# A change to a kernel

A Trainium2 kernel in raw Bass. Each change is traced through the code before it is run; then its result is given, and at the end why.

## The inputs

From the reference program:

~~~python
D_MODEL = 1024
BATCH = 1
SEQ = 512
DEPTH = 2
RMS_EPS = 1e-6
HEAD_DIM = 64
A_Q_HEADS = 8
A_KV_HEADS = 2
A_GROUP = A_Q_HEADS // A_KV_HEADS
A_WINDOW = 128
B_HEADS = 8
ATTN_BLOCK = 128
EVEN_IN = (A_Q_HEADS + 2 * A_KV_HEADS + 3 * B_HEADS) * HEAD_DIM + B_HEADS
EVEN_MIX = (A_Q_HEADS + B_HEADS) * HEAD_DIM
C_HEADS = 16
C_HEAD_DIM = 64
C_INNER = C_HEADS * C_HEAD_DIM
C_GROUPS = 2
C_HPG = C_HEADS // C_GROUPS
C_STATE = 128
C_CONV = 4
C_CHUNK = 128
C_CONV_DIM = C_INNER + 2 * C_GROUPS * C_STATE
D_HEADS = 4
D_KEY = D_MODEL // 2
D_VAL = D_MODEL
D_HK = D_KEY // D_HEADS
D_HV = D_VAL // D_HEADS
D_GATE_RANK = 16
D_GATE_NORM = 16.0
D_CHUNK = 64
ODD_IN = C_INNER + C_CONV_DIM + C_HEADS + 2 * D_KEY + D_VAL + D_GATE_RANK + D_VAL
ODD_MIX = C_INNER + D_VAL
MOE_GROUPS = 4
MOE_EPG = 8
MOE_EXPERTS = MOE_GROUPS * MOE_EPG
MOE_TOPK = 2
MOE_FF = 512
MOE_BLOCK = 128
N_EVEN = (DEPTH + 1) // 2
N_ODD = DEPTH // 2
kernel_name = 'hybrid_swa_fox_ssd_gla_hmoe'
~~~

The reference program's inputs, by name, type and shape:

~~~text
x: float32 [1, 512, 1024]
norm_mix: float32 [2, 1024]
norm_moe: float32 [2, 1024]
norm_final: float32 [1024]
even_w_in: float32 [1, 1024, 2312]
even_sinks: float32 [1, 8]
even_forget_bias: float32 [1, 8]
even_w_out: float32 [1, 1024, 1024]
odd_w_in: float32 [1, 1024, 5664]
odd_conv_w: float32 [1, 4, 1536]
odd_conv_b: float32 [1, 1536]
odd_dt_bias: float32 [1, 16]
odd_a_log: float32 [1, 16]
odd_d_skip: float32 [1, 16]
odd_ssd_norm: float32 [1, 1024]
odd_gk_w: float32 [1, 16, 512]
odd_gk_b: float32 [1, 512]
odd_gla_norm: float32 [1, 256]
odd_w_out: float32 [1, 2048, 1024]
moe_w_group: float32 [2, 1024, 4]
moe_b_group: float32 [2, 4]
moe_w_router: float32 [2, 1024, 32]
moe_b_router: float32 [2, 32]
moe_w_gate: float32 [2, 32, 1024, 512]
moe_w_up: float32 [2, 32, 1024, 512]
moe_w_down: float32 [2, 32, 512, 1024]
~~~

## The kernel

This version passes the check below. Parts that the changes do not touch are left out, as marked.

~~~python
from contextlib import ExitStack
import numpy as np
import concourse.bass as bass
from concourse import mybir
from concourse.alu_op_type import AluOpType as ALU
ACT = mybir.ActivationFunctionType
AX = mybir.AxisListType
F32 = mybir.dt.float32
BF16 = mybir.dt.bfloat16
U32 = mybir.dt.uint32
I32 = mybir.dt.int32
P = 128
# ... lines 13 to 15 left out
class Steps:
    def __init__(self, eng, sem):
        self.eng, self.sem, self.count = eng, sem, 0
    def __call__(self, instruction):
        self.count += 1
        instruction.then_inc(self.sem, 1)
        self.eng.wait_ge(self.sem, self.count)
def build(nc, x, norm_mix, norm_moe, norm_final, even_w_in, even_sinks, even_forget_bias, even_w_out,
# ... lines 24 to 26 left out
    T, D = x.shape[1:]
    NT, KC = T // P, D // P
# ... lines 29 to 41 left out
    OVS = 9
    NPARAMS = 19
# ... lines 44 to 50 stand in the diff
    with ctx:
        def sb(name, shape, dt=F32):
            return ctx.enter_context(nc.sbuf_tensor(name, shape, dt))
        made = {}
        def sem(name):
            if name not in made:
                made[name] = ctx.enter_context(nc.semaphore(name))
# ... lines 58 to 63 stand in the diff
        def at(kb, *shape, dt=F32):
            n = int(np.prod(shape))
            a = arena[:, int(kb * 256):int(kb * 256) + n]
            names = "abcd"[:len(shape)]
            if len(shape) == 1:
                return a
            pat = "p (" + " ".join(names) + ") -> p " + " ".join(names)
            return a.rearrange(pat, **{k: v for k, v in zip(names[1:], shape[1:])})
        def unit(n):
            return ring[:, n % RING, :].rearrange("p (c n) -> p c n", c=8)
        ident = sb("ident", [P, P])
        upper = sb("upper", [P, P], BF16)
        ones_b = sb("ones_b", [P, P], BF16)
        dist = sb("dist", [P, 256])
        cmask = sb("cmask", [P, P])
# ... lines 79 to 86 stand in the diff
        fbias = sb("fbias", [8, 1])
        sink8 = sb("sink8", [P, HQ])
        rbias = sb("rbias", [NR, 2])
        dskip = sb("dskip", [P, 16])
        dtb = sb("dtb", [16, 1])
        acol = sb("acol", [16, 1])
# ... lines 93 to 96 left out
        datok = sb("datok", [P, NT, 2, 16])
        endb = sb("endb", [P, 3, 16])
# ... lines 99 to 106 left out
        B = [ctx.enter_context(nc.psum_tensor(f"bank{i}", [P, 512], F32)) for i in range(8)]
        hnT = at(0, 8, 512)
# ... lines 109 to 117 left out
        def loaded(eng, n):
            eng.wait_ge(unit_loaded[n % RING], 16 * (n // RING + 1))
# ... lines 120 to 137 left out
        xin = [at(32, D), at(36, D)]
        xT = [at(40, 8, CAP), at(42, 8, CAP)]
        sg, hb = at(44, 512), at(46, 512)
        hT = [at(48, 4, CAP), at(49, 4, CAP)]
# ... lines 142 to 147 stand in the diff
        em8, ei8 = at(59.375, NT, 8), at(59.5, NT, 8).bitcast(U32)
        gf, rt_dv, rt_gs = at(59.625, NT), at(59.65625, NT), at(59.6875, NT, NG)
# ... lines 150 to 157 left out
        cmp2 = at(67, OVR, E)
        XS, Y = at(16, NT, D), at(32, NT, D)
# ... lines 160 to 169 stand in the diff
        CONV = [8, 9, 10, 11, 0, 1, 2, 3, 4, 5, 6, 7]
        TURNED = [0, 1, 4, 5, 6, 7, 8, 9, 10, 11]
        yT = at(16, 8, 512)
        V = at(32, NT, D)
# ... lines 174 to 180 stand in the diff
        fin_o = at(16, NT, D)
        odec = sb("odec", [P, 4, 8])
        def norm_act(act, k, src, junk):
            for t in range(NT):
                if k == 0:
                    act.wait_ge(x_loaded[t], 16)
                nc.scalar.activation(junk(t), src[:, t, :], ACT.Square,
                                     accum_out=ssq[:, t:t + 1]).then_inc(sem("norm_squares"), 1)
            act.wait_ge(sem("norm_recip"), k + 1)
            nc.scalar.activation(rstd[:, 0:NT], rstd[:, 0:NT], ACT.Sqrt).then_inc(sem("norm_rstd"), 1)
        def norm_dve(dve, step, k, src, dst, dstT, gain, first=False):
# ... lines 192 to 204 left out
                dve.wait_ge(sem("norm_turned"), 8 * k + i + 1)
# ... lines 206 to 210 left out
        def norm_pe(pe, k, rows, strided):
            for i in range(2 * NT):
# ... lines 213 to 216 left out
                for j in range(4):
                    c = 4 * g + j
                    if strided:
                        src = rows[:, t, :].rearrange("p (q c) -> p c q", c=KC)[:, c, :]
                    else:
                        src = rows[:, t, c * P:c * P + P]
                    last = nc.tensor.transpose(B[i % 2][:, j * P:j * P + P], src, ident[:, :])
                last.then_inc(sem("norm_turned"), 1)
# ... lines 225 to 229 left out
        def project(dst, t, w, col, n):
            for c in range(KC):
                last = nc.tensor.matmul(dst, hnT[:, c, t * P:t * P + P], w[:, c, col:col + n],
                                        start=c == 0, stop=c == KC - 1)
            return last
        @block.sync
        def _(sp):
            w_ev = even_w_in[0].rearrange("(p c) n -> p c n", c=8)
            w_od = odd_w_in[0].rearrange("(p c) n -> p c n", c=8)
# ... lines 239 to 255 stand in the diff
                    sp.wait_ge(sem(name), count)
                elif n >= 0:
                    L = 0 if n < OD else 1
                    e, j = divmod(n - MOE[L], 3)
                    sp.wait_ge(sem("down_used") if j == 2 else sem("gate_up_used"), E * L + e + 1)
            def load(n, src, cols=512):
                freed(n - RING)
                sp.dma_start(unit(n)[:, :, 0:cols], src).then_inc(unit_loaded[n % RING], 16)
            for t in range(NT):
                sp.dma_start(h[:, t, :], x[0, t * P:t * P + P, :]).then_inc(x_loaded[t], 16)
            for dst, src in ((gmix, norm_mix), (gmoe, norm_moe)):
                for layer in range(2):
                    sp.dma_start(dst[:, layer, :], src[layer].rearrange("(p c) -> p c", c=8)).then_inc(
# ... lines 269 to 274 left out
            sp.dma_start(xrows.rearrange("(n p) d -> p n d", p=P),
                         zrow.unsqueeze(1).to_broadcast([P, XROWS // P, D])).then_inc(sem("rows_zeroed"), 16)
            sp.dma_start(yrows[E * CAP:, :].rearrange("(n p) d -> p n d", p=P),
                         zrow.unsqueeze(1).to_broadcast([P, OVR * CAP // P, D])).then_inc(sem("rows_zeroed"), 16)
            load(EV_OUT + 1, wo_ev[:, :, 512:1024])
            def expert(L, i, u, first):
                e = 2 * i + u
                base = MOE[L] + 3 * u
                for j, w in enumerate((moe_w_gate, moe_w_up, moe_w_down)):
# ... lines 284 to 288 left out
                    if j == 2:
                        src = w[L, bass.ds(e, 1)].rearrange("a (p c) n -> p (a c n)", c=4)
                    else:
                        src = w[L, bass.ds(e, 1)].rearrange("a (p c) n -> p (a c n)", c=8)
# ... lines 293 to 295 left out
            def moe(L):
# ... lines 297 to 313 left out
                with sp.If(n_over > 0):
                    sp.wait_ge(sem("down_used"), E * (L + 1))
                    with sp.Fori(0, n_over) as b:
# ... lines 317 to 319 left out
                        for j, w in enumerate((moe_w_gate, moe_w_up, moe_w_down)):
                            src = w[L, bass.ds(e, 1)].rearrange("a (p c) n -> p (a c n)", c=4 if j == 2 else 8)
                            sp.dma_start(ring[:, (MOE[L] + j) % RING, :], src).then_inc(sem(f"over{L}_weights"), 16)
# ... lines 323 to 325 left out
            for i, c0 in enumerate(od_cols):
                load(OD + i, w_od[:, :, c0:c0 + 512])
# ... lines 328 to 335 stand in the diff
                sp.dma_start(out[0, t * P:t * P + P, :], fin_o[:, t, :]).then_inc(sem("out_stored"), 16)
            sp.wait_ge(sem("out_stored"), 16 * NT)
        @block.gpsimd
        def _(pool):
            g = nc.gpsimd
            step = Steps(pool, sem("pool_steps"))
            step(g.memset(ident[:, :], 0.0))
# ... lines 343 to 348 stand in the diff
            for m in (tri, upper, ones_b, gmask, ones_f):
# ... lines 350 to 370 left out
            pool.wait_ge(sem("norm_turned"), 8)
# ... lines 372 to 403 left out
            pool.wait_ge(sem("scan_mask"), 1)
# ... lines 405 to 417 stand in the diff
            step(g.memset(m64, 1.0))
            step(g.memset(ATT, 0.0))
            g.memset(m64.rearrange("p (c n) -> p c n", c=8)[:, :, 0:1], 0.0).then_inc(sem("scan_mask"), 1)
# ... lines 421 to 423 left out
            pool.dma_start(h[:, :, :], hsave.rearrange("(t p) d -> p t d", p=P)).then_inc(
                sem("residual_loaded2"), 16)
            moe(1)
            pool.dma_start(fin_g, norm_final.rearrange("(a n) -> a n", a=1).to_broadcast([P, D])).then_inc(
                sem("final_gain"), 16)
        def even_keep(name, bank, copy, done):
            if name[:2] == "qa":
# ... lines 431 to 433 left out
                copy(qpad[kv:kv + 64, 2 * m + 1, :], bank[64:128, :]).then_inc(done, 1)
            elif name == "ka":
                copy(kaT, bank[:, :]).then_inc(done, 1)
            elif name == "va":
                copy(va, bank[:, :].rearrange("p (t n) -> p t n", t=NT)).then_inc(done, 1)
            elif name[:2] in ("qb", "kb"):
                m, dst = int(name[2]), qb if name[0] == "q" else kb
                copy(dst[0:64, 2 * m, :], bank[0:64, :])
                copy(dst[0:64, 2 * m + 1, :], bank[64:128, :]).then_inc(done, 1)
            elif name[:2] == "vb":
                copy(vb[:, int(name[2]), :], bank[:, :]).then_inc(done, 1)
            elif name[:2] == "pt":
                n, m = int(name[2]), int(name[4])
                a = 1 if n == 0 else 0
                copy(PTA[:, 2 * m:2 * m + 2, a:2, :],
                     bank[:, :].rearrange("p (h a q) -> p h a q", h=2, a=2)[:, :, a:2, :]).then_inc(done, 1)
            elif name[:2] == "pv":
                n = int(name[2])
                copy(headsA[:, :, n * P:n * P + P], bank[:, :].rearrange("p (m q) -> p m q", m=4)).then_inc(done, 1)
        @block.scalar
        def _(act):
            s = nc.scalar
            step = Steps(act, sem("act_steps"))
            copy = lambda o, i: s.activation(o, i, ACT.Copy)
            loads = [
                (wf[:, :, :], even_w_in[0].rearrange("(p c) n -> p c n", c=8)[:, :, 2304:2312]),
                (fbias[:, :], even_forget_bias[0].rearrange("(p c) -> p c", c=1)),
                (sink8[:, :], even_sinks[0:1, :].to_broadcast([P, HQ])),
                (prow[CONVW:CONVW + 48, :], odd_conv_w[0].rearrange("j (c p) -> (j c) p", p=P)),
                (prow[CONVB:CONVB + 12, :], odd_conv_b[0].rearrange("(c p) -> c p", p=P)),
                (prow[GKB:GKB + 4, :], odd_gk_b[0].rearrange("(c p) -> c p", p=P)),
# ... lines 465 to 471 stand in the diff
                (rbias[NG:NR, 1:2], moe_b_router[1].rearrange("(p c) -> p c", c=1)),
                (dskip[:, :], odd_d_skip[0:1, :].to_broadcast([P, 16])),
# ... lines 474 to 480 left out
            for dst, src in loads:
                act.dma_start(dst, src, allow_slow_non_contiguous=True).then_inc(sem("params"), 16)
# ... lines 483 to 496 left out
            def window_exp(n):
                k0 = P if n == 0 else 0
                act.wait_ge(sem("a_max"), n + 1)
                for hh in range(HQ):
                    s.activation(SA[:, hh, k0:256], SA[:, hh, k0:256], ACT.Exp,
                                 bias=stat[:, hh // 4, hh % 4:hh % 4 + 1], scale=0.125,
                                 accum_out=ssq[:, hh:hh + 1]).then_inc(sem("a_exp"), 1)
                s.activation(stat[:, 2:4, :], stat[:, 2:4, :], ACT.Exp).then_inc(sem("a_exp"), 1)
# ... lines 505 to 509 left out
            for i in range(4 * HQ + 4):
# ... lines 511 to 518 left out
                if i >= 4:
                    j = i - 4
                    hh, n = divmod(j, 4)
                    act.wait_ge(sem("b_turned"), j + 1)
                    if n == 0 and hh >= 2:
                        act.wait_ge(sem("b_values"), hh - 1)
                    s.activation(PTB[:, hh % 2, 0:n + 1, n * P:n * P + P],
# ... lines 526 to 532 stand in the diff
                             bias=rbias[:, L:L + 1]).then_inc(sem("logits_kept"), 1)
                act.wait_ge(sem("route_args"), L + 1)
                step(s.activation(rt_gs, rt_gs, ACT.Exp))
                s.activation(rt_dv, rt_dv, ACT.Exp).then_inc(sem("route_exps"), 1)
                def silu(i, u):
                    act.wait_ge(sem("gate_up_used"), E * L + 2 * i + u + 1)
                    s.activation(sg[64:128, :], B[0][0:64, :], ACT.Silu).then_inc(sem("gated"), 1)
                def y_store(i, u):
                    act.wait_ge(sem("down_used"), E * L + 2 * i + u + 1)
                    s.activation(ysb[u], B[4 + u][:, :], ACT.Copy).then_inc(sem("y_kept"), 1)
# ... lines 543 to 558 left out
                with act.If(n_over > 0):
                    with act.Fori(0, n_over) as b:
                        act.wait_ge(sem(f"over{L}_steps"), OVS * b + 3)
                        s.activation(sg[64:128, :], B[0][0:64, :], ACT.Silu).then_inc(sem(f"over{L}_steps"), 1)
                        act.wait_ge(sem(f"over{L}_steps"), OVS * b + 8)
                        act.wait_ge(sem("y0_stored"), 32 * (E // 2) * (L + 1))
                        s.activation(ysb[0], B[4][:, :], ACT.Copy).then_inc(sem(f"over{L}_steps"), 1)
# ... lines 566 to 574 left out
            s.activation(pcol[:, 0:74], B[7][:, 0:74], ACT.Copy).then_inc(sem("pcol_kept"), 1)
# ... lines 576 to 578 left out
            step(s.activation(dtx[0:16], B[4][0:16, :], ACT.Identity, bias=dtb[:, 0:1]))
            step(s.activation(dt2[0:16], dtx[0:16], ACT.Abs))
# ... lines 581 to 587 stand in the diff
                             scale=pcol[:, CONVW + 36 + ch:CONVW + 37 + ch]).then_inc(sem("conv_first"), 1)
                act.wait_ge(sem("conv_summed"), j + 1)
                if j < 2:
                    dst = BT[:, j, :]
                elif j < 4:
                    dst = CT[:, j - 2, :]
                else:
                    dst = cso[j % 2]
# ... lines 596 to 621 stand in the diff
                    act.wait_ge(sem("gate_keys"), d)
                step(s.activation(g1, B[4 + d % 2][:, :], ACT.Identity, bias=pcol[:, GKB + d:GKB + d + 1]))
                step(s.activation(g2, g1, ACT.Abs))
                step(s.activation(g2, g2, ACT.Exp, scale=-1.0))
# ... lines 626 to 629 left out
                s.activation(gke, g1, ACT.Exp, scale=1.0 / 16).then_inc(sem("gla_exps"), 1)
            for i in range(0, 8, 2):
                act.wait_ge(sem("v_products"), i + 1)
                half, t = divmod(i, NT)
                copy(V[:, t, half * 512:half * 512 + 512], B[4 + i % 4][:, :]).then_inc(sem("v_kept_act"), 1)
            for t in range(NT):
                act.wait_ge(sem("o_products"), t + 1)
                act.wait_ge(sem("gla_states"), min(2 * t + 2, 7))
                for d in range(4):
                    src = B[2 * (t % 2) + d // 2][:, (d % 2) * 256:(d % 2) * 256 + 256]
# ... lines 640 to 643 left out
                for a in range(2):
                    copy(O[:, t, a * 512:a * 512 + 512], B[2 * (t % 2) + a][:, :]).then_inc(sem("o_kept"), 1)
# ... lines 646 to 657 left out
        def _(dve):
            v = nc.vector
            step = Steps(dve, sem("dve_steps"))
            copy = v.tensor_copy
# ... lines 662 to 714 left out
            for i in range(4 * HQ + 2):
                if i < 4 * HQ:
                    n, bank = i % 4, B[2 + i % 4]
# ... lines 718 to 729 left out
                if i >= 9 and (i - 9) % 8 == 4 or i == 4 * HQ + 1:
# ... lines 731 to 747 stand in the diff
                step(v.memset(gp, -BIG))
                step(copy(gp[:, :, 0:NG], lg[:, :, 0:NG]))
# ... lines 750 to 752 left out
                step(copy(gf, gi8[:, :, 0]))
# ... lines 754 to 762 left out
                v.tensor_tensor(rt_dv, em8[:, :, 1], em8[:, :, 0], ALU.subtract).then_inc(sem("route_args"), 1)
                for k in range(2):
                    step(v.tensor_tensor(onehot[k], bc_out(it32[:, :], NT), bc_in(ef[:, k, :], E), ALU.is_equal))
                v.tensor_tensor(cntb, onehot[0], onehot[1], ALU.add).then_inc(sem("picks"), 1)
# ... lines 767 to 854 left out
            v.tensor_tensor_scan(acsT[0:16], m128[0:16], dt2[0:16], 0.0, ALU.mult, ALU.add).then_inc(sem("decays"), 1)
            for j in range(CH + 2):
                if j < CH:
                    ch, bank, a = CONV[j], B[j % 2], acc[j % 2]
                    dve.wait_ge(sem("conv_first"), j + 1)
                    for back in (1, 2, 3):
                        row = CONVW + 12 * (3 - back) + ch
                        ins = v.scalar_tensor_tensor(out=a[:, back:512], in0=bank[:, 0:512 - back],
# ... lines 863 to 866 left out
                        else:
                            ins.then_inc(sem("conv_summed"), 1)
                if j >= 2:
                    i = TURNED.index(j - 2) if j - 2 in TURNED else None
                    if i is not None:
                        dve.wait_ge(sem("conv_turned"), i + 1)
                        src = B[2 + i % 2][:, :].rearrange("p (t n) -> p t n", t=NT)
                        dst = Btok[:, :, i, :] if i < 2 else XS[:, :, (i - 2) * P:(i - 2) * P + P]
                        copy(dst, src).then_inc(sem("conv_tkept"), 1)
# ... lines 876 to 882 left out
            dve.wait_ge(sem("conv_tkept"), 10)
            def seg_args(c):
                if c:
# ... lines 886 to 904 stand in the diff
                return row.rearrange("p (h n) -> p h n", n=64)
            for c in range(NT):
                seg_args(c)
                xc = heads_of(XS[:, c, :])
                step(v.tensor_tensor(heads_of(Y[:, c, :]), xc, bc_in(dskip[:, :], 64), ALU.mult))
                step(v.tensor_tensor(xc, xc, bc_in(datok[:, c, 0, :], 64), ALU.mult))
                dve.wait_ge(sem("chunk_exps"), c + 1)
                v.tensor_tensor(heads_of(xdec), xc, bc_in(endb[:, 2, :], 64), ALU.mult).then_inc(sem("x_decayed"), 1)
                if c < NT - 1:
                    dve.wait_ge(sem("state_products"), c + 1)
                    for g in range(2):
                        pg = prev[:, g * 512:g * 512 + 512]
                        if c == 0:
                            ins = copy(pg, B[2 + g][:, :])
                        else:
                            step(v.tensor_tensor(heads_of(pg), heads_of(pg), bc_in(endb[:, 0, 8 * g:8 * g + 8], 64),
                                                 ALU.mult))
                            ins = v.tensor_tensor(pg, pg, B[2 + g][:, :], ALU.add)
                    ins.then_inc(sem("states_kept"), 1)
                dve.wait_ge(sem("ydiag"), c + 1)
                for g in range(2):
                    yc = Y[:, c, g * 512:g * 512 + 512]
                    if c:
                        step(v.tensor_tensor(heads_of(tmp), heads_of(B[g][:, :]),
# ... lines 929 to 939 stand in the diff
            for d in range(4):
                dve.wait_ge(sem("gla_log"), d + 1)
                step(v.scalar_tensor_tensor(out=g1, in0=g1, scalar=0.0, in1=g2, op0=ALU.min, op1=ALU.subtract))
                step(v.tensor_tensor_scan(g3, m64, g1, 0.0, ALU.mult, ALU.add))
                ends = g3.rearrange("p (c n) -> p c n", n=64)[:, :, 63]
                v.tensor_tensor(g1.rearrange("p (c n) -> p c n", n=64), bc_in(ends, 64),
                                g3.rearrange("p (c n) -> p c n", n=64), ALU.subtract).then_inc(sem("gla_sums"), 1)
# ... lines 947 to 959 left out
                copy(KTOK[:, :, d * P:d * P + P],
                     B[1][:, :].rearrange("p (t n) -> p t n", t=NT)).then_inc(sem("k_turned_kept"), 1)
            for i in range(1, 8, 2):
# ... lines 963 to 968 stand in the diff
                    src = B[4 + d // 2][:, (d % 2) * 256:(d % 2) * 256 + 256]
                    if c == 0:
                        ins = copy(ST[:, d, :], src)
                    else:
# ... lines 973 to 979 stand in the diff
            dve.wait_ge(sem("o_rstd"), 1)
            dve.wait_ge(sem("o_kept"), 8)
            for i in range(8):
                half, t = divmod(i, NT)
# ... lines 984 to 990 left out
            for i in range(2 * NT):
                t, g = i // 2, i % 2
                dve.wait_ge(sem("o_turned"), i + 1)
# ... lines 994 to 1001 stand in the diff
            dve.wait_ge(sem("norm_rows"), 6 * NT)
# ... lines 1003 to 1005 left out
        def _(pe):
            mm, turn = nc.tensor.matmul, nc.tensor.transpose
# ... lines 1008 to 1026 left out
            for j, name in enumerate(JOBS):
                bank = job_bank(j)
# ... lines 1029 to 1087 left out
            for i in range(4 * HQ + 3):
                if i < 4 * HQ:
                    hh, n = divmod(i, 4)
# ... lines 1091 to 1107 left out
            for j in range(8):
                half, t = divmod(j, NT)
# ... lines 1110 to 1112 left out
                    pe.wait_ge(sem("mixer_added"), j - 3)
# ... lines 1114 to 1116 left out
                last.then_inc(sem("out_products"), 1)
# ... lines 1118 to 1212 left out
            moe(0)
# ... lines 1214 to 1220 stand in the diff
                    n = OD_BC + j // 4
                    if j % 4 == 0:
                        loaded(pe, n)
                    if j >= 2:
                        pe.wait_ge(sem("conv_summed"), j - 1)
                    project_T(B[j % 2][:, :], unit(n), (j % 4) * P, P).then_inc(sem("conv_products"), 1)
                if j >= 1 and j - 1 in TURNED:
                    i = TURNED.index(j - 1)
                    pe.wait_ge(sem("conv_out"), j)
                    if i >= 2:
                        pe.wait_ge(sem("conv_tkept"), i - 1)
                    src = BT[:, i, :] if i < 2 else cso[(j - 1) % 2]
# ... lines 1233 to 1235 left out
            pe.wait_ge(sem("decays"), 1)
            for t in range(NT):
                turn(B[5][:, t * 32:t * 32 + 16], dtx[0:16, t * P:t * P + P], ident[0:16, 0:16])
                last = turn(B[5][:, t * 32 + 16:t * 32 + 32], acsT[0:16, t * P:t * P + P], ident[0:16, 0:16])
            last.then_inc(sem("decays_turned"), 1)
            for g in range(2):
                for c in range(NT):
                    last = mm(B[6 + g][:, c * P:c * P + P], BT[:, g, c * P:c * P + P], CT[:, g, c * P:c * P + P],
# ... lines 1244 to 1259 stand in the diff
                    pe.wait_ge(sem("y_summed"), 2 * c)
                    for g in range(2):
                        mm(B[g][:, :], CT[:, g, c * P:c * P + P], prev[:, g * 512:g * 512 + 512], start=True, stop=True)
                if c < NT - 1:
                    for g in range(2):
                        last = mm(B[2 + g][:, :], Btok[:, c, g, :], xdec[:, g * 512:g * 512 + 512],
                                  start=True, stop=True)
                    last.then_inc(sem("state_products"), 1)
                pe.wait_ge(sem("mt_ready"), 4 * c + 4)
                for hh in range(16):
# ... lines 1270 to 1290 stand in the diff
                if d < 4:
# ... lines 1292 to 1297 left out
                    project_T(B[q][:, :], unit(OD_Q), d * P, P).then_inc(sem("gla_products"), 1)
                    project_T(B[q + 1][:, :], unit(OD_K), d * P, P).then_inc(sem("gla_products"), 1)
# ... lines 1300 to 1311 left out
            for i in range(8):
                half, t = divmod(i, NT)
# ... lines 1314 to 1316 left out
                    pe.wait_ge(sem("v_kept_act") if i % 2 == 0 else sem("v_kept_dve"), (i - 4) // 2 + 1)
# ... lines 1318 to 1320 left out
            pe.wait_ge(sem("v_kept_act"), 4)
            pe.wait_ge(sem("v_kept_dve"), 4)
            for t in range(NT):
# ... lines 1324 to 1330 left out
                for j in range(2):
# ... lines 1332 to 1340 left out
                    if c < 7:
                        for d in range(4):
                            last = mm(B[4 + d // 2][:, (d % 2) * 256:(d % 2) * 256 + 256],
# ... lines 1344 to 1350 stand in the diff
                    loaded(pe, OD_R + half)
                if i >= 4:
                    pe.wait_ge(sem("r_gate"), i - 3)
                project(B[4 + i % 4][:, :], t, unit(OD_R + half), 0, 512).then_inc(sem("r_products"), 1)
            pe.wait_ge(sem("o_scaled"), 16)
            for i in range(2 * NT):
# ... lines 1357 to 1359 left out
                for j in range(4):
                    c = 4 * g + j
# ... lines 1362 to 1377 stand in the diff
        'odd_gk_w', 'odd_gk_b', 'odd_gla_norm', 'odd_w_out', 'moe_w_group', 'moe_b_group', 'moe_w_router',
# ... lines 1379 to 1395 left out
~~~

## The check

Each version is built for the chip and then run in the instruction-level simulator with its race detector on. The run must end, and the outputs must be finite and agree with the reference within bounds. A version can fail by a data race, a semaphore race, a deadlock, NaN or inf, wrong values, a read of memory that it has not written, or a refusal by the build. The simulator fills memory that was never written with NaN and refuses most reads of bytes that still belong to an earlier tile. The race detector takes semaphore waits and drains, with what follows from them, as order. Queue order serves between TensorE's matmuls and transposes, except in the row-tile case below; on another engine it does not order a compute instruction's write after an earlier compute instruction's read, whatever the distance. It also counts as data races, when nothing orders them, two engines on one PSUM bank and 32-partition quadrant, reads included; two matmuls from different row tiles of one tiling mode into one bank and quadrant; and two Pool instructions in which different Q7 cores both read or both write the same 16 partitions, the cores being counted from each operand's start partition. A wait on an engine's compute instruction covers its earlier compute instructions. Most reads of SBUF or PSUM bytes last written under another tensor's name are refused, padding included.

## Change 1, to the kernel above

~~~diff
--- before.py
+++ after.py
@@ -44,7 +44,8 @@
     EV_IN, EV_OUT = 0, 5
     MOE0 = 7
     OD = MOE0 + 3 * E
-    OD_BC, OD_XS, OD_Z, OD_Q, OD_K, OD_V, OD_R, OD_OUT = OD, OD + 1, OD + 3, OD + 5, OD + 6, OD + 7, OD + 9, OD + 11
+    OD_BC, OD_XS, OD_Z, OD_Q, OD_K, OD_V, OD_R = OD, OD + 1, OD + 3, OD + 5, OD + 6, OD + 7, OD + 11
+    OD_OUT = (OD + 9, OD + 13)
     MOE1 = OD + 15
     MOE = (MOE0, MOE1)
     ctx = ExitStack()
@@ -58,6 +59,7 @@
             return made[name]
         xrows = nc.dram_tensor("xrows", [XROWS, D], F32).ap()
         yrows = nc.dram_tensor("yrows", [XROWS, D], F32).ap()
+        sums_d = nc.dram_tensor("sums_d", [16, T], F32).ap()
         hsave = nc.dram_tensor("hsave", [T, D], F32).ap()
         ring = sb("ring", [P, RING, 8 * 512])
         arena = sb("arena", [P, 104 * 256])
@@ -79,8 +81,7 @@
         tri = sb("tri", [P, P])
         gmask = sb("gmask", [P, P])
         wf = sb("wf", [P, 8, 8])
-        wdg = sb("wdg", [P, 8, 32])
-        prow = sb("prow", [80, P])
+        wdg = sb("wdg", [P, 8, 48])
         pcol = sb("pcol", [P, 80])
         gmix = sb("gmix", [P, 2, 8])
         gmoe = sb("gmoe", [P, 2, 8])
@@ -142,6 +143,7 @@
         ysb = [at(50, 512), at(52, 512)]
         yg = at(54, 8, D)
         wr = at(86, 8, NR)
+        prow = at(87.25, P)[0:80]
         lgT = at(56, 512)
         lg = at(58, NT, NR)
         gp, gm8, gi8 = at(59, NT, 8), at(59.125, NT, 8), at(59.25, NT, 8).bitcast(U32)
@@ -160,10 +162,9 @@
         BT, CT = at(48, 2, 512), at(52, 2, 512)
         Btok, CBT = at(56, NT, 2, P), at(60, 2, NT, P)
         MT = [at(64, 16, P), at(72, 16, P)]
-        acc = [at(64, 512), at(66, 512)]
-        cso = [at(68, 512), at(70, 512)]
-        zt = [at(64, 512), at(66, 512)]
-        seg = [at(80, 4, P), at(82, 4, P)]
+        acc = [at(32, 512), at(34, 512)]
+        cso = [at(36, 512), at(38, 512)]
+        zt = [at(80, 512), at(82, 512)]
         xdec, prev = at(84, D), at(88, D)
         tmp = at(92, 512)
         dtx, dt2, acsT, m128 = at(96, 512), at(98, 512), at(100, 512), at(102, 512)
@@ -174,7 +175,7 @@
         O = V
         QD, ATT, KTOK, ST = at(48, 4, 512), at(56, 4, 512), at(64, NT, 512), at(72, 4, 256)
         g1, g2, g3, gen, gke, gki, gkd = (at(76 + 2 * i, 512) for i in range(7))
-        glrT, gkw, m64 = at(90, 512), at(92, 512), at(94, 512)
+        glrT, gkw, m64 = at(94, 512), at(90, 512), at(92, 512)
         oT = at(56, 8, 512)
         rt = [at(76, 512), at(78, 512)]
         fin_g = at(0, D)
@@ -239,17 +240,18 @@
             wo_ev = even_w_out[0].rearrange("(c p) n -> p c n", p=P)
             wo_od = odd_w_out[0].rearrange("(k c p) n -> k p c n", k=2, p=P)
             ev_cols = [(0, 512), (512, 256), (768, 512), (1280, 512), (1792, 512)]
-            od_cols = [2048, 1024, 1536, 0, 512, 2576, 3088, 3600, 4112, 4640, 5152]
+            od_cols = [2048, 1024, 1536, 0, 512, 2576, 3088, 3600, 4112]
             last_use = {EV_IN: ("job_done", JI["qa3"] + 1), EV_IN + 1: ("job_done", JI["va"] + 1),
                         EV_IN + 2: ("job_done", JI["qb3"] + 1), EV_IN + 3: ("job_done", JI["kb3"] + 1),
                         EV_IN + 4: ("job_done", JI["vb3"] + 1), EV_OUT: ("out_products", 4),
                         EV_OUT + 1: ("out_products", 8),
                         OD_BC: ("conv_products", 4), OD_XS: ("conv_products", 8), OD_XS + 1: ("conv_products", 12),
-                        OD_Z: ("z_products", 4), OD_Z + 1: ("z_products", 8),
+                        OD_Z: ("z_products", 7), OD_Z + 1: ("z_products", 8),
                         OD_Q: ("gla_products", 11), OD_K: ("gla_products", 12),
                         OD_V: ("v_products", 4), OD_V + 1: ("v_products", 8),
                         OD_R: ("r_products", 4), OD_R + 1: ("r_products", 8)}
-            last_use.update({OD_OUT + i: ("out_products", 8 + 4 * (i + 1)) for i in range(4)})
+            last_use.update({OD_OUT[kg] + half: ("out_products", 8 + 8 * kg + 4 * (half + 1))
+                             for kg in range(2) for half in range(2)})
             def freed(n):
                 if n in last_use:
                     name, count = last_use[n]
@@ -328,8 +330,12 @@
                 if i == 0:
                     for t in range(NT):
                         sp.wait_ge(sem(f"gathered{t}"), 32)
-            for i in range(4):
-                load(OD_OUT + i, wo_od[i % 2, :, :, (i // 2) * 512:(i // 2) * 512 + 512])
+            for kg in range(2):
+                if kg == 1:
+                    for half in range(2):
+                        load(OD_R + half, w_od[:, :, 4640 + half * 512:5152 + half * 512])
+                for half in range(2):
+                    load(OD_OUT[kg] + half, wo_od[kg, :, :, half * 512:half * 512 + 512])
             moe(1)
             for t in range(NT):
                 sp.wait_ge(sem("final_rows"), t + 1)
@@ -343,6 +349,7 @@
             step(g.affine_select(out=ident[:, :], in_=ident[:, :], compare_op=ALU.not_equal, fill=1.0, base=0,
                                  pattern=[[-1, P]], channel_multiplier=1))
             g.memset(zrow, 0.0).then_inc(sem("zero_row"), 1)
+            step(g.memset(wdg[:, :, 16:32], 0.0))
             step(g.memset(qpad, 0.0))
             step(g.memset(qb[64:128], 0.0))
             step(g.memset(qb[64:66], 1.0))
@@ -405,13 +412,9 @@
             for q in range(4 * NT):
                 c, qq = divmod(q, 4)
                 pool.wait_ge(sem("seg_exp"), q + 1)
-                if qq == 0:
+                if q == 0:
                     pool.wait_ge(sem("cb_kept"), 2)
-                    if c == 0:
-                        pool.wait_ge(sem("conv_tkept"), 10)
-                    if c >= 2:
-                        pool.wait_ge(sem("ydiag"), c - 1)
-                g.tensor_tensor(MT[c % 2][:, 4 * qq:4 * qq + 4, :], seg[q % 2],
+                g.tensor_tensor(MT[c % 2][:, 4 * qq:4 * qq + 4, :], MT[c % 2][:, 4 * qq:4 * qq + 4, :],
                                 bc_out(CBT[:, qq // 2, c, :], 4), ALU.mult).then_inc(sem("mt_ready"), 1)
             pool.wait_ge(sem("norm_turned"), 32)
             pool.dma_start(gkw[0:16, :], odd_gk_w[0]).then_inc(sem("gk_loaded"), 16)
@@ -465,7 +468,7 @@
                 (prow[SSDN:SSDN + 8, :], odd_ssd_norm[0].rearrange("(c p) -> c p", p=P)),
                 (prow[GLAN:GLAN + 2, :], odd_gla_norm[0].rearrange("(c p) -> c p", p=P)),
                 (wdg[:, :, 0:16], odd_w_in[0].rearrange("(p c) n -> p c n", c=8)[:, :, 2560:2576]),
-                (wdg[:, :, 16:32], odd_w_in[0].rearrange("(p c) n -> p c n", c=8)[:, :, 4624:4640]),
+                (wdg[:, :, 32:48], odd_w_in[0].rearrange("(p c) n -> p c n", c=8)[:, :, 4624:4640]),
                 (rbias[0:NG, 0:1], moe_b_group[0].rearrange("(p c) -> p c", c=1)),
                 (rbias[NG:NR, 0:1], moe_b_router[0].rearrange("(p c) -> p c", c=1)),
                 (rbias[0:NG, 1:2], moe_b_group[1].rearrange("(p c) -> p c", c=1)),
@@ -526,7 +529,7 @@
                                  B[6 + j % 2][:, 0:(n + 1) * P].rearrange("p (c n) -> p c n", c=n + 1),
                                  ACT.Copy).then_inc(sem("b_tkept"), 1)
             def moe(L):
-                act.wait_ge(sem("mixer_added"), 8 * (L + 1))
+                act.wait_ge(sem("mixer_added"), (8, 24)[L])
                 norm_act(act, 1 if L == 0 else 4, h, lambda t: xs[:, t, :])
                 act.wait_ge(sem("logits"), L + 1)
                 s.activation(lgT[0:NR, :], B[2][0:NR, :], ACT.Identity,
@@ -581,7 +584,18 @@
             step(s.activation(dt2[0:16], dt2[0:16], ACT.Exp, scale=-1.0))
             step(s.activation(dt2[0:16], dt2[0:16], ACT.Ln, bias=1.0))
             s.activation(acol[:, :], acol[:, :], ACT.Exp).then_inc(sem("dt_log"), 1)
+            s.activation(glrT[0:16], B[4][32:48, :], ACT.Copy).then_inc(sem("rank_kept"), 1)
+            def spread(c):
+                act.dma_start(MT[c % 2], sums_d[:, c * P:c * P + P].unsqueeze(0).to_broadcast([P, 16, P])).then_inc(
+                    sem(f"spread{c % 2}"), 16)
             for j in range(CH):
+                if j == 1:
+                    act.wait_ge(sem("decays"), 1)
+                    act.dma_start(sums_d, acsT[0:16]).then_inc(sem("sums_saved"), 16)
+                if j == 4:
+                    act.wait_ge(sem("sums_saved"), 16)
+                    spread(0)
+                    spread(1)
                 ch = CONV[j]
                 act.wait_ge(sem("conv_products"), j + 1)
                 s.activation(acc[j % 2], B[j % 2][:, :], ACT.Identity, bias=pcol[:, CONVB + ch:CONVB + ch + 1],
@@ -596,26 +610,28 @@
                     if j >= 6:
                         act.wait_ge(sem("conv_turned"), j - 3)
                 s.activation(dst, acc[j % 2], ACT.Silu).then_inc(sem("conv_out"), 1)
-            for c in range(NT + 1):
-                if c < NT:
-                    for qq in range(4):
-                        q = 4 * c + qq
-                        act.wait_ge(sem("seg_args"), q + 1)
-                        s.activation(seg[q % 2], seg[q % 2], ACT.Exp).then_inc(sem("seg_exp"), 1)
-                    act.wait_ge(sem("chunk_args"), c + 1)
-                    step(s.activation(endb[:, 2, :], endb[:, 2, :], ACT.Exp))
-                    step(s.activation(endb[:, 0, :], endb[:, 0, :], ACT.Exp))
-                    s.activation(endb[:, 1, :], datok[:, c, 1, :], ACT.Exp).then_inc(sem("chunk_exps"), 1)
-            for i in range(8):
-                act.wait_ge(sem("z_products"), i + 1)
-                if i >= 2:
-                    act.wait_ge(sem("z_used"), i - 1)
-                s.activation(zt[i % 2], B[4 + i % 2][:, :], ACT.Silu).then_inc(sem("z_gate"), 1)
+            for c in range(NT):
+                for qq in range(4):
+                    q = 4 * c + qq
+                    act.wait_ge(sem("seg_args"), q + 1)
+                    part = MT[c % 2][:, 4 * qq:4 * qq + 4, :]
+                    s.activation(part, part, ACT.Exp).then_inc(sem("seg_exp"), 1)
+                act.wait_ge(sem("chunk_args"), c + 1)
+                step(s.activation(endb[:, 2, :], endb[:, 2, :], ACT.Exp))
+                step(s.activation(endb[:, 0, :], endb[:, 0, :], ACT.Exp))
+                s.activation(endb[:, 1, :], datok[:, c, 1, :], ACT.Exp).then_inc(sem("chunk_exps"), 1)
+                for half in range(2):
+                    i = 2 * c + half
+                    act.wait_ge(sem("z_products"), i + 1)
+                    if i >= 2:
+                        act.wait_ge(sem("z_used"), i - 1)
+                    s.activation(zt[half], B[4 + half][:, :], ACT.Silu).then_inc(sem("z_gate"), 1)
+                if 1 <= c < NT - 1:
+                    act.wait_ge(sem("ydiag"), c)
+                    spread(c + 1)
+            act.wait_ge(sem("ydiag"), NT)
             act.wait_ge(sem("z_used"), 8)
-            norm_act(act, 3, Y, lambda t: at(64, NT, D)[:, t, :])
-            act.wait_ge(sem("rank_products"), 1)
-            act.wait_ge(sem("norm_turned"), 32)
-            s.activation(glrT[0:16], B[4][0:16, :], ACT.Copy).then_inc(sem("rank_kept"), 1)
+            norm_act(act, 3, Y, lambda t: at(16, NT, D)[:, t, :])
             for d in range(4):
                 act.wait_ge(sem("gla_products"), 3 * d + 1)
                 if d:
@@ -731,17 +747,16 @@
                     pair = (i - 9 - 4) // 8 if i <= 4 * HQ else HQ // 2 - 1
                     dve.wait_ge(sem("b_values"), 2 * pair + 2)
                     copy(headsB[:, pair, :], B[pair % 2][:, :]).then_inc(sem("b_heads"), 1)
-            def add_out(j0, kg):
-                for j in range(8):
-                    half, t = divmod(j, NT)
-                    dve.wait_ge(sem("out_products"), j0 + j + 1 if kg == 1 else j0 + 8 * half + NT + t + 1)
-                    dst = h[:, t, half * 512:half * 512 + 512]
-                    bank = B[2 + j % 4] if kg == 1 else B[j]
-                    v.tensor_tensor(dst, dst, bank[:, :], ALU.add).then_inc(sem("mixer_added"), 1)
+            def add_out(count, j, bank):
+                half, t = divmod(j, NT)
+                dve.wait_ge(sem("out_products"), count)
+                dst = h[:, t, half * 512:half * 512 + 512]
+                v.tensor_tensor(dst, dst, bank[:, :], ALU.add).then_inc(sem("mixer_added"), 1)
             dve.wait_ge(sem("residual_loaded"), 16)
-            add_out(0, 1)
+            for j in range(8):
+                add_out(j + 1, j, B[2 + j % 4])
             def moe(L):
-                dve.wait_ge(sem("mixer_added"), 8 * (L + 1))
+                dve.wait_ge(sem("mixer_added"), (8, 24)[L])
                 norm_dve(dve, step, 1 if L == 0 else 4, h, xs, hnT, gmoe[:, L, :])
                 dve.wait_ge(sem("logits_turned"), L + 1)
                 step(copy(lg, B[3][:, 0:NT * NR].rearrange("p (t e) -> p t e", t=NT)))
@@ -886,19 +901,13 @@
                     dve.wait_ge(sem("chunk_exps"), c)
                     dve.wait_ge(sem("states_kept"), c)
                     dve.wait_ge(sem("y_summed"), 2 * c)
-                for qq in range(4):
-                    q = 4 * c + qq
-                    bank = B[4 + q % 2]
-                    dve.wait_ge(sem("sums_spread"), q + 1)
-                    if q >= 2:
-                        dve.wait_ge(sem("mt_ready"), q - 1)
-                    step(copy(endb[:, 0, 4 * qq:4 * qq + 4],
-                              bank[:, :].rearrange("p (h n) -> p h n", h=4)[:, :, P - 1]))
-                    for j in range(4):
-                        hh = 4 * qq + j
-                        ins = v.tensor_scalar(seg[q % 2][:, j, :], bank[:, j * P:j * P + P],
-                                              datok[:, c, 1, hh:hh + 1], 0.0, ALU.subtract, ALU.min)
-                    ins.then_inc(sem("seg_args"), 1)
+                dve.wait_ge(sem(f"spread{c % 2}"), 16 * (c // 2) + 16)
+                step(copy(endb[:, 0, :], MT[c % 2][:, :, P - 1]))
+                for hh in range(16):
+                    ins = v.tensor_scalar(MT[c % 2][:, hh, :], MT[c % 2][:, hh, :],
+                                          datok[:, c, 1, hh:hh + 1], 0.0, ALU.subtract, ALU.min)
+                    if hh % 4 == 3:
+                        ins.then_inc(sem("seg_args"), 1)
                 v.tensor_tensor(endb[:, 2, :], endb[:, 0, :], datok[:, c, 1, :],
                                 ALU.subtract).then_inc(sem("chunk_args"), 1)
             def heads_of(row):
@@ -929,11 +938,11 @@
                                              bc_in(endb[:, 1, 8 * g:8 * g + 8], 64), ALU.mult))
                         step(v.tensor_tensor(yc, yc, tmp, ALU.add))
                     v.tensor_tensor(yc, yc, B[6 + g][:, :], ALU.add).then_inc(sem("y_summed"), 1)
-            for i in range(8):
-                half, t = divmod(i, NT)
-                dve.wait_ge(sem("z_gate"), i + 1)
-                yc = Y[:, t, half * 512:half * 512 + 512]
-                v.tensor_tensor(yc, yc, zt[i % 2], ALU.mult).then_inc(sem("z_used"), 1)
+                for half in range(2):
+                    dve.wait_ge(sem("y_summed"), 2 * c + half + 1)
+                    dve.wait_ge(sem("z_gate"), 2 * c + half + 1)
+                    yc = Y[:, c, half * 512:half * 512 + 512]
+                    v.tensor_tensor(yc, yc, zt[half], ALU.mult).then_inc(sem("z_used"), 1)
             dve.wait_ge(sem("z_used"), 8)
             norm_dve(dve, step, 3, Y, Y, yT, pcol[:, SSDN:SSDN + 8])
             dve.wait_ge(sem("scan_mask"), 2)
@@ -963,6 +972,7 @@
                 dve.wait_ge(sem("v_products"), i + 1)
                 half, t = divmod(i, NT)
                 copy(V[:, t, half * 512:half * 512 + 512], B[4 + i % 4][:, :]).then_inc(sem("v_kept_dve"), 1)
+            dve.wait_ge(sem("residual_loaded2"), 16)
             for c in range(7):
                 dve.wait_ge(sem("gla_states"), c + 1)
                 for d in range(4):
@@ -973,7 +983,9 @@
                         ins = v.scalar_tensor_tensor(out=ST[:, d, :], in0=ST[:, d, :], scalar=odec[:, d, c:c + 1],
                                                      in1=src, op0=ALU.mult, op1=ALU.add)
                 ins.then_inc(sem("gla_states_kept"), 1)
+                add_out(8 + c + 1, c, B[6 + c % 2])
                 dve.wait_ge(sem("gla_states_kept"), c + 1)
+            add_out(16, 7, B[7])
             dve.wait_ge(sem("o_squares"), 16)
             step(v.tensor_scalar(ssq[:, :], ssq[:, :], 1.0 / 256, EPS, ALU.mult, ALU.add))
             v.reciprocal(rstd[:, :], ssq[:, :]).then_inc(sem("o_recip"), 1)
@@ -994,8 +1006,9 @@
                 v.tensor_tensor(oT[:, 4 * g:4 * g + 4, t * P:t * P + P],
                                 B[i % 2][:, :].rearrange("p (c n) -> p c n", c=4),
                                 bc_in(gla8[:, 4 * g:4 * g + 4], P), ALU.mult).then_inc(sem("o_tkept"), 1)
-            dve.wait_ge(sem("residual_loaded2"), 16)
-            add_out(8, 2)
+            dve.wait_ge(sem("mixer_added"), 16)
+            for j in range(8):
+                add_out(16 + j + 1, j, B[j])
             moe(1)
             norm_dve(dve, step, 5, h, fin_o, None, None)
             dve.wait_ge(sem("final_gain"), 16)
@@ -1214,7 +1227,7 @@
             norm_pe(pe, 2, xs, True)
             turn(B[7][:, 0:74], prow[0:74, :], ident[0:74, 0:74]).then_inc(sem("pcol_turned"), 1)
             for c in range(KC):
-                last = mm(B[4][0:16, :], wdg[:, c, 0:16], hnT[:, c, :], start=c == 0, stop=c == KC - 1)
+                last = mm(B[4][0:48, :], wdg[:, c, :], hnT[:, c, :], start=c == 0, stop=c == KC - 1)
             last.then_inc(sem("dt_products"), 1)
             for j in range(CH + 1):
                 if j < CH:
@@ -1244,16 +1257,14 @@
                               start=True, stop=True)
                 last.then_inc(sem("cb_products"), 1)
             pe.wait_ge(sem("cb_kept"), 2)
+            pe.wait_ge(sem("rank_kept"), 1)
             for c in range(NT):
-                for qq in range(4):
-                    q = 4 * c + qq
-                    if q >= 2:
-                        pe.wait_ge(sem("seg_args"), q - 1)
-                    for j in range(4):
-                        hh = 4 * qq + j
-                        last = mm(B[4 + q % 2][:, j * P:j * P + P], ident[0:16, hh:hh + 1].to_broadcast([16, P]),
-                                  acsT[0:16, c * P:c * P + P], start=True, stop=True)
-                    last.then_inc(sem("sums_spread"), 1)
+                for half in range(2):
+                    if c == 0:
+                        loaded(pe, OD_Z + half)
+                    else:
+                        pe.wait_ge(sem("z_gate"), 2 * c + half - 1)
+                    project(B[4 + half][:, :], c, unit(OD_Z + half), 0, 512).then_inc(sem("z_products"), 1)
                 pe.wait_ge(sem("x_decayed"), c + 1)
                 if c:
                     pe.wait_ge(sem("states_kept"), c)
@@ -1270,21 +1281,9 @@
                     last = mm(B[6 + hh // 8][:, (hh % 8) * 64:(hh % 8) * 64 + 64], MT[c % 2][:, hh, :],
                               XS[:, c, hh * 64:hh * 64 + 64], start=True, stop=True)
                 last.then_inc(sem("ydiag"), 1)
-            pe.wait_ge(sem("seg_args"), 4 * NT)
-            for i in range(8):
-                half, t = divmod(i, NT)
-                if t == 0:
-                    loaded(pe, OD_Z + half)
-                if i >= 2:
-                    pe.wait_ge(sem("z_gate"), i - 1)
-                project(B[4 + i % 2][:, :], t, unit(OD_Z + half), 0, 512).then_inc(sem("z_products"), 1)
             norm_pe(pe, 3, Y, False)
             pe.wait_ge(sem("z_gate"), 8)
-            for c in range(KC):
-                last = mm(B[4][0:16, :], wdg[:, c, 16:32], hnT[:, c, :], start=c == 0, stop=c == KC - 1)
-            last.then_inc(sem("rank_products"), 1)
             pe.wait_ge(sem("gk_loaded"), 16)
-            pe.wait_ge(sem("rank_kept"), 1)
             loaded(pe, OD_Q)
             loaded(pe, OD_K)
             for d in range(5):
@@ -1344,7 +1343,20 @@
                                       KTOK[lo:lo + 64, t, d * P:d * P + P], V[lo:lo + 64, t, d * 256:d * 256 + 256],
                                       start=True, stop=True)
                         last.then_inc(sem("gla_states"), 1)
+                    half, tt = divmod(c, NT)
+                    if tt == 0:
+                        loaded(pe, OD_OUT[0] + half)
+                    if c < 2:
+                        pe.wait_ge(sem("v_kept_act"), 4)
+                        pe.wait_ge(sem("v_kept_dve"), 4)
+                    else:
+                        pe.wait_ge(sem("mixer_added"), 8 + c - 1)
+                    for k in range(KC):
+                        last = mm(B[6 + c % 2][:, :], yT[:, k, tt * P:tt * P + P], unit(OD_OUT[0] + half)[:, k, :],
+                                  start=k == 0, stop=k == KC - 1)
+                    last.then_inc(sem("out_products"), 1)
             pe.wait_ge(sem("gla_states_kept"), 7)
+            pe.wait_ge(sem("mixer_added"), 16)
             for i in range(8):
                 half, t = divmod(i, NT)
                 if t == 0:
@@ -1362,16 +1374,14 @@
                     last = turn(B[i % 2][:, j * P:j * P + P], O[:, t, c * P:c * P + P], ident[:, :])
                 last.then_inc(sem("o_turned"), 1)
             pe.wait_ge(sem("o_tkept"), 8)
-            for half in range(2):
-                for kg in range(2):
-                    n = OD_OUT + 2 * half + kg
-                    loaded(pe, n)
-                    for t in range(NT):
-                        for c in range(KC):
-                            src = (yT, oT)[kg]
-                            last = mm(B[4 * half + t][:, :], src[:, c, t * P:t * P + P], unit(n)[:, c, :],
-                                      start=kg == 0 and c == 0, stop=kg == 1 and c == KC - 1)
-                        last.then_inc(sem("out_products"), 1)
+            for j in range(8):
+                half, t = divmod(j, NT)
+                if t == 0:
+                    loaded(pe, OD_OUT[1] + half)
+                for c in range(KC):
+                    last = mm(B[j][:, :], oT[:, c, t * P:t * P + P], unit(OD_OUT[1] + half)[:, c, :],
+                              start=c == 0, stop=c == KC - 1)
+                last.then_inc(sem("out_products"), 1)
             moe(1)
 _INS = ['x', 'norm_mix', 'norm_moe', 'norm_final', 'even_w_in', 'even_sinks', 'even_forget_bias', 'even_w_out',
         'odd_w_in', 'odd_conv_w', 'odd_conv_b', 'odd_dt_bias', 'odd_a_log', 'odd_d_skip', 'odd_ssd_norm',
~~~

### Trace

1. Hunks in order.
- OD_R moves to OD+11 and OD_OUT becomes the pair (OD+9, OD+13).
- DRAM `sums_d` [16, T] is new.
- `wdg` becomes 48 wide, and `prow` moves into the arena at 87.25.
- acc/cso move to 32..40, zt to 80..84, seg goes.
- glrT, gkw, m64 move to 94, 90, 92.
- SP: last uses of Z and OUT, and the load order.
- Pool: memset of wdg columns 16:32, and in-place MT multiply with waits removed.
- ACT: rank copy, `sums_saved`, `spread0/1`, z gates inside the chunk loop, norm 3 junk at 16..32.
- DVE: arguments in MT, z multiply per chunk, half of the output projection added during the GLA loop.
- PE: M=48 product in B[4], z products per chunk, yT products in B[6]/B[7], oT products in B[0..7].

2. Ring. The SP order is OD..OD+8 from `od_cols` (9 entries), then OD+9, OD+10, then R = OD+11, OD+12, then OD+13, OD+14, and MOE1 = OD+15. PE consumes in the same order. Last uses: z index is 2c+half, so half 0 ends at product 7 and half 1 at 8. OUT gives 12, 16, 20, 24, matching PE's 8 earlier products, 8 for yT and 8 for oT. No load waits on a later unit's use. R columns 4640 and 5152 are the removed entries, and `wo_od[kg, ..., half]` matches yT then oT.

3. wdg. Can unset columns reach the product? Columns 0:16 and 32:48 come by DMA and 16:32 by `step(g.memset(wdg[:, :, 16:32], 0.0))`, issued at the start of Pool's stream. The names of Pool's early signals to PE are left out. Pool reaches MoE 0 long afterwards, and PE's product follows norm 2. Output `B[4][0:48]` starts at partition 0. ACT reads rows 32:48, a legal start, into `glrT[0:16]`. `pe.wait_ge(sem("rank_kept"), 1)` precedes the first z product in B[4].

4. prow at 87.25: 22336 + 128 floats ends at 87.75. wr ends at 86 + 288/256 = 87.125, and yg ends at 86, so MoE 0 does not touch it as printed. It is loaded at the start and read by `turn(B[7][:, 0:74], prow[0:74, :]...)`. xdec (84..88) overwrites it only after the conv stage. Whether an even-layer buffer covers 87.25 stands in lines left out; nothing printed does.

5. acc/cso at 32..40 share bytes with Y rows 0 and 1. Does DVE write Y too early? Before Y it has waited for `conv_turned` 10. `TURNED.index(11)` is 9, and that transpose waited `conv_out` 12, so the last Silu read of acc and all PE reads of cso are done. At the front, ACT's first acc write waits `conv_products` 1, behind PE's norm 2, hence behind the MoE combine on DVE. That order closes both ends.

6. Spread. `decays` comes from the DVE scan before its conv loop, and ACT waits for it at j=1, after `dt_log`; no cycle. The store increments `sums_saved` to 16, awaited at j=4 before the DRAM reads. MT[0], MT[1] (64..80) have no conv user now. The source [1,16,128] broadcasts to [128,16,128], with 512-byte last runs.
DVE waits: c=0 spread0>=16, c=1 spread1>=16, c=2 spread0>=32, c=3 spread1>=32. ACT issues spread(2) at c=1 after ydiag 1 and spread(3) at c=2 after ydiag 2. Each semaphore has one DMA in flight, as the Trainium skill's DMA page advises. ydiag follows `mt_ready` 4c+4, which follows the ACT exp and the DVE write. So Pool's and DVE's removed waits are replaced by this chain.

7. MT in place. `step(copy(endb[:, 0, :], MT...P - 1))` finishes before the subtracts overwrite it. The increment at hh%4==3 gives seg_args 4c+qq+1 and covers the three earlier heads. ACT then exponentiates and Pool multiplies that same quarter; quarters are disjoint. `endb[:,0]` is rewritten at c>=1 only after chunk_exps c and states_kept c. The values equal the old ident broadcast of acsT.

8. z cycle. PE c=0: products 1, 2. ACT c=0: four exps, then gates 1, 2. DVE c=0: x_decayed, states, y_summed 1, 2, z_used 1, 2. PE c=1 waits z_gate 1, 2 for B[4], B[5]. ACT c=1 waits seg_args 5..8, which DVE gives after chunk 0, then z_used 1, 2, then ydiag 1. For c=3: z_products 7, 8, z_used 5, 6. All are met. The first B[5] write must follow DVE's read of the turned decays; PE has `cb_kept` 2, whose DVE position is left out, and the old B[5] write at q=1 depended on it equally.

9. Norm 3 junk at 16..32 covers XS. PE's reads end by `act.wait_ge(sem("ydiag"), NT)`, and DVE's by z_used 8. yT is written afterwards from the transposes.

10. gkw 90..92 meets prev, and m64 92..94 meets tmp. Pool writes both after norm_turned 32, which stands behind all DVE chunk work and PE's prev reads. glrT 94..96 is written in the conv stage; tmp ends at 94, dtx starts at 96, gkd ends at 90, so it survives.

11. GLA loop, banks: O uses 0..3, states 4 and 5, the new products 6 and 7. c=0, 1 wait v_kept 4 and 4. c=2 waits mixer_added 9 (j=0 added, B[6] free), c=7 waits 14 (j=5, B[7] free). DVE at c increments gla_states_kept before waiting out_products 9+c, so PE's next state is not blocked. The eighth add uses out_products 16 and B[7]. PE waits mixer_added 16 before R products reuse banks 4..7. yT stays live, since V/O occupy 32..48.

12. h is now added earlier. DVE waits residual_loaded2, whose DMA follows scan_mask. Could its hidden wait depend on a later stage? Lines 421 to 423 are left out; the printed code shows no dependence on o_tkept. The second add waits mixer_added 16, and MoE 1 waits 24 = 8+8+8.

13. Final products B[0..7]: o_tkept 8 frees 0 and 1. o_scaled 16 follows DVE's `o_kept` 8 wait for banks 2 and 3, and it should follow the r gates for 4..7, where the multiply lines are left out. The add on B[j] waits 16+j+1 and each bank is written once.

14. Weighing: no printed line leads to a race, cycle or wrong value. The riskiest new access is the spread DMA overwriting MT[c%2], closed by `act.wait_ge(sem("ydiag"), c)`. Residual risk lies in prow's arena bytes in the even layer and the hidden wait before the reload of h. The forecast is a pass.

Verdict before the run: it passes the check (chance of passing: 77 in 100).

### Result

The version passed the check.

## Why change 1 passed

A near version read memory that it had not written, or went out of bounds:

~~~text
RuntimeError: Attempt to read data for sbuf tensor wdg (id: 16) accessed memory that's partially uninitialized
~~~

From that version to this one:

~~~diff
--- before.py
+++ after.py
@@ -350,4 +350,5 @@
                                  pattern=[[-1, P]], channel_multiplier=1))
             g.memset(zrow, 0.0).then_inc(sem("zero_row"), 1)
+            step(g.memset(wdg[:, :, 16:32], 0.0))
             step(g.memset(qpad, 0.0))
             step(g.memset(qb[64:128], 0.0))
~~~

The fragile place is the merged product. `wdg` grew to 48 columns, and the two weight loads fill `wdg[:, :, 0:16]` and `wdg[:, :, 32:48]`. Nothing loads the middle 16, yet `mm(B[4][0:48, :], wdg[:, c, :], hnT[:, c, :], ...)` takes all 48 as its stationary operand. The gap lets ACT read the second result at `B[4][32:48, :]`, starting at partition 32. `step(g.memset(wdg[:, :, 16:32], 0.0))` writes those bytes early in Pool's stream.

The near version differs only by lacking that line, and its message names `wdg` as partially uninitialized. The deciding rule is the check's own: memory never written may as a rule not be read by a plain matmul. It holds even though the two printed reads concern rows 0:16 and 32:48 of the bank, and rows 16:32 of the product have no printed reader. The message does not name the reading instruction; likely it is this matmul.

Another new reuse, that of the MT buffers, closes in printed lines: `spread(c + 1)` overwrites an MT buffer only after `act.wait_ge(sem("ydiag"), c)`. Moving the rank copy ahead of the z products is covered by `pe.wait_ge(sem("rank_kept"), 1)`. The Pool-to-PE order behind the memset runs through lines left out; the passing run with the race detector on settles it for the simulator.

On a chip. No chip run of this version is shown, and a pass in the simulator leaves that open.

The trace in hindsight. The forecast was right. Step 3 decided it: it asked whether unset columns of `wdg` reach the product and closed that with the Pool memset, the very line whose absence failed the near version. Step 14 instead ranked the MT spread as riskiest; its `ydiag` wait does close it. Steps 3, 4, 8, 12 and 13 rested partly on left-out lines: Pool's early signals, even-layer use of the bytes at 87.25, the place of `cb_kept`, the reload of `h`, and the gate multiplies on banks 4 to 7. The pass settles these doubts for the simulator only.

To carry over. When two small weight blocks are merged into one padded matmul operand so that each result starts on a legal partition, check that the padding columns are written before the product, even if their output rows are never read.
